# A change to a kernel

A Trainium2 kernel in Tile. Each change is traced through the code before it is run; then its result is given, and at the end why.

## The inputs

From the reference program:

~~~python
D_MODEL = 1024
BATCH = 1
SEQ = 512
DEPTH = 2
HEAD_DIM = 64
N_HEADS = D_MODEL // HEAD_DIM
D_FF = 4 * D_MODEL
DECAY_LORA = 64
AAA_LORA = 64
GATE_LORA = 160
N_SHIFT_MIX = 6
BLOCK_Q = 128
N_A_LAYERS = DEPTH // 2
N_B_LAYERS = DEPTH - N_A_LAYERS
NORM_EPS = 1e-6
GN_EPS = 64e-5
DEPTH_2 = 1
M_HEADS = 4
M_HEAD_DIM = 128
M_WIDTH = M_HEADS * M_HEAD_DIM
M_CHUNK = 128
CONV_WIDTH = 4
N_HEADS_2 = 8
N_KV_GROUPS = 2
N_REP = N_HEADS_2 // N_KV_GROUPS
N_HEAD_DIM = 64
N_WIDTH = N_HEADS_2 * N_HEAD_DIM
N_KV_WIDTH = N_KV_GROUPS * N_HEAD_DIM
CMP_BLOCK = 32
CMP_STRIDE = 16
CMP_HIDDEN = 2 * N_HEAD_DIM
SEL_BLOCK = 64
SEL_TOPK = 16
WINDOW = 512
NSA_Q_BLOCK = 64
REL_BUCKETS = 32
REL_MAX_DIST = 1024
N_BRANCH = 2
BRANCH_WIDTH = 512
D_FF_2 = -(-8 * D_MODEL // (3 * 256)) * 256
RMS_EPS = 1e-6
BIG = 1e9
IN_SIZES = (M_WIDTH, M_WIDTH, M_WIDTH, M_WIDTH, M_HEADS, M_HEADS,
            N_WIDTH, 6 * N_KV_WIDTH, 3 * N_HEADS_2, N_BRANCH * D_MODEL)
D_IN_TOTAL = sum(IN_SIZES)
def setup_inputs(seed=0):
    out = dict(first_inputs(seed))
    for name, value in second_inputs(seed + 1).items():
        if name != "x":
            out[name + "_2"] = value
    return out
def setup_inputs(seed=0):
    import zlib
    import numpy as np
    out = dict(_drawn_inputs(seed))
    spreads = {}
    factors = {'rwkv_w1': 8.0,
     'rwkv_w2': 8.0,
     'rwkv_a0': 4.129,
     'rwkv_a1': 4.284,
     'rwkv_a2': 4.305,
     'rwkv_k_k': 4.366,
     'rwkv_k_a': 3.219,
     'rwkv_lnx_w': 3.779,
     'rwkv_lnx_b': 8.0,
     'kv_norm_g': 4.382,
     'k_norm_g': 7.987,
     'attn_norm_g': 8.0,
     'q_norm_g': 8.0,
     'g_norm_mix_2': 7.857,
     'b_in_2': 3.533,
     'g_mlstm_head_2': 33.513,
     'pe_cmp_2': 5.161,
     'g_norm_ffn_2': 13.249,
     'g_final_2': 22.945}
    for name, (base, spread) in spreads.items():
        noise = np.random.default_rng([zlib.crc32(name.encode()), seed]).standard_normal(out[name].shape)
        drawn = base * np.exp(spread * noise) if base else spread * noise
        out[name] = __import__('jax').numpy.asarray(drawn.astype(out[name].dtype))
    for name, factor in factors.items():
        out[name] = (out[name] * factor).astype(out[name].dtype)
    return out
~~~

## The kernel

This version passes the check below. Parts that the changes do not touch are left out, as marked.

~~~python
from contextlib import ExitStack
import numpy as np
import concourse.bass as bass
import concourse.tile as tile
from concourse import mybir
F32 = mybir.dt.float32
F32R = mybir.dt.float32r
I32 = mybir.dt.int32
AF = mybir.ActivationFunctionType
OP = mybir.AluOpType
AX = mybir.AxisListType
PSUM = bass.MemoryType.PSUM
T, D, KT = 512, 1024, 8
# ... lines 14 to 18 left out
def _constants():
# ... lines 20 to 32 left out
    at = 0
    for name, a in parts.items():
        CONST[name] = (at, a.shape[1])
        at += a.shape[1]
    return np.concatenate(list(parts.values()), 1).astype(np.float32)
PV = {}
# ... lines 39 to 50 left out
def _vectors(i):
    cols, at = [], 0
    def put(name, v):
        nonlocal at
        c = v.reshape(-1, 128).T
        PV[name] = (at, c.shape[1])
        at += c.shape[1]
        cols.append(c)
# ... lines 59 to 69 left out
    b = np.split(i["b_in_2"][0], IN_AT[:-1])
# ... lines 71 to 83 left out
    return np.ascontiguousarray(np.concatenate(cols, 1))
def _cols(w, width=128, rows=128):
    k, m = w.shape
    return w.reshape(k // rows, rows, m // width, width).transpose(2, 1, 0, 3).reshape(m // width, rows, k // rows * width)
def _rows(w, n=512):
    k, m = w.shape
    e = 1024 // n
    return w.reshape(k // 128 // e, e, 128, m // n, n).transpose(3, 0, 2, 1, 4).reshape(-1, 128, 1024)
def _halves(w):
    return np.concatenate([_cols(h).reshape(4, 2, 128, 512).transpose(0, 2, 1, 3).reshape(4, 128, 1024)
                           for h in np.split(w, 2)])
def _layout(i):
# ... lines 96 to 102 left out
    g1 = i["rwkv_g1"][0]
    a["g1"] = np.concatenate([_cols(g1[:, :128]), _cols(g1[:, 128:], 32)], 2)[0]
# ... lines 105 to 108 left out
    for j in range(2):
        a[f"mlp_in{j}"] = _cols(i["mlp_w_in"][j])
        a[f"mlp_out{j}"] = np.concatenate([_cols(g) for g in np.split(i["mlp_w_out"][j], 4)])
# ... lines 112 to 117 left out
    w = np.split(i["w_in_2"][0], IN_AT[:-1], axis=1)
# ... lines 119 to 128 left out
    b = np.split(i["b_in_2"][0], IN_AT[:-1])
# ... lines 130 to 142 left out
class Core:
# ... lines 144 to 147 left out
    def pool(self, name, bufs=1, st=None, **k):
        return (st or self.st).enter_context(self.tc.tile_pool(name=name, bufs=bufs, **k))
    def setup(self):
# ... lines 151 to 153 left out
        self.wst = self.pool("wst", 3)
# ... lines 155 to 158 left out
        self.vec = self.const.tile(list(self.ins["vec"].shape), F32, name="vec")
        self.cst = self.const.tile(list(self.ins["cst"].shape), F32, name="cst")
    def c(self, name):
        at, n = CONST[name]
        return self.cst[:, at:at + n]
    def v(self, name, k):
        at, _ = PV[name]
        return self.vec[:, at + k:at + k + 1]
    def t(self, name, shape=None, dt=F32):
        return self.tmp.tile(shape or [128, T], dt, name=name, tag="t")
    def chunk(self, src, rows=128, cols=1024, pool=None, low=None):
        nc = self.nc
        w = self.wst.tile([128, 1024], F32, name="w")
        h, l = ((pool or self.wsp).tile([128, cols if pool else 1024], F32R, name=n) for n in ("wh", "wl"))
        w, h, l = (z[:rows, :cols] for z in (w, h, l))
        nc.sync.dma_start(out=w, in_=src)
        nc.scalar.activation(h, w, AF.Copy)
        n = cols // 2
        for eng, s in zip(low or (nc.vector, nc.gpsimd), (slice(0, n), slice(n, cols))):
            eng.tensor_tensor(l[:, s], w[:, s], h[:, s].bitcast(F32), op=OP.subtract)
        return h, l
    def split(self, h, l, src, eng=None):
        nc = self.nc
        nc.scalar.activation(h, src, AF.Copy)
        (eng or nc.vector).tensor_tensor(l, src, h.bitcast(F32), op=OP.subtract)
# ... lines 184 to 195 left out
    def fms(self, ws, xs, m=128):
        ps = [self.mm.tile([128, T], F32, name="p") for _ in ws]
        n = len(xs)
        for k, x in enumerate(xs):
            s = slice(k * m, (k + 1) * m)
            for p, w in zip(ps, ws):
                self.mul3(p[:m], (w[0][:, s], w[1][:, s]), x, k == 0, k == n - 1)
        return [p[:m] for p in ps]
    def rsqrt(self, y, x, w):
# ... lines 205 to 207 left out
        for _ in range(3):
# ... lines 209 to 211 left out
    def rms(self, pool, parts, col, row=None, n=T, adds=None):
        nc = self.nc
        acc, last = self.t("acc")[:, :n], None
        for k, x in enumerate(parts):
            if k == 0:
                nc.scalar.activation(acc, x, AF.Square)
            else:
                s = self.t("sq")[:, :n]
                nc.scalar.activation(s, x, AF.Square)
                if adds and k == KT - 1:
                    last = s
                else:
                    (adds or nc.vector).tensor_tensor(acc, acc, s, op=OP.add)
# ... lines 225 to 227 left out
        at = [(i, x) for x in (acc, last) if x is not None for i in range(n)]
# ... lines 229 to 248 left out
    def rwkv(self):
# ... lines 250 to 252 left out
        R = self.pool("rw", st=st)
# ... lines 254 to 258 left out
        gh = R.tile([128, 2, T], F32R, name="gh")
        gl = R.tile([128, 2, T], F32R, name="gl")
        sr = ExitStack()
        R2 = self.pool("rw2", st=sr)
        AR = R2.tile([128, 8, 8, 2, 64], F32, name="AR")
# ... lines 264 to 268 left out
        XH = X.tile([128, KT, T], F32R, name="XH")
        XL = X.tile([128, KT, T], F32R, name="XL")
# ... lines 271 to 274 left out
        ps = ExitStack()
        sm = self.pool("sm", 4, st=ps, space=PSUM)
        land = [AR[:, k].rearrange("p a b c -> p (a b c)")[:, :T] for k in range(KT)]
        xT = ins["xT"].rearrange("(k p) t -> k p t", p=128)
        wa = self.wst.tile([128, 1024], F32, name="w")
# ... lines 280 to 288 left out
        by = W0.tile([128, 2, 8, 2], F32, name="by")
        at = PV["rwkv_norm_g"][0]
# ... lines 291 to 298 left out
        at = PV["w0"][0]
        half = self.vec[:, at:at + 16]
        nc.gpsimd.tensor_scalar(half, half, 0.5, None, op0=OP.mult)
        at = PV["k_a"][0]
# ... lines 303 to 312 left out
        def wa_split(j):
            for e in range(2):
                wa_parts[j, e] = [W0.tile([128, 512], F32R, name=n, bufs=4) for n in ("wah", "wal")]
                self.split(*wa_parts[j, e], wa_x[j, e])
        inner = [sm.tile([128, T], F32, name="s") for _ in range(2)]
        hh = RV.tile([128, KT, T], F32R, name="hh", tag="V")
        def inner_term(k, eng=nc.gpsimd):
            h, l = hh[:, k], W0.tile([128, T], F32R, name="hl", bufs=7)
            self.split(h, l, land[k], eng)
# ... lines 322 to 334 left out
        E = mybir.EngineType
        order = tc.manual_schedule(engines={E.PE, E.Activation, E.DVE, E.Pool})
        order.__enter__()
# ... lines 338 to 344 left out
        cols = lambda n, at: ins["g1"][:, at:at + 8 * n]
        feed = [(ins[n][j], 1024) for n in ("wk", "wr") for j in range(8)]
        feed += [(cols(128, 0), 1024)] + [(ins["wv"][j], 1024) for j in range(8)] + [(ins["g2"][0:128], 1024)]
        feed = iter(feed)
        both = (nc.vector, nc.gpsimd)
        ahead, low = [], [both]
        def fetch(*_):
            w = ahead.pop() if ahead else None
            for src, n in feed:
                ahead.append(self.chunk(src, cols=n, low=low[0]))
                break
            return w
        low[0] = (nc.vector, nc.vector)
        fetch()
        low[0] = both
# ... lines 360 to 365 left out
        def outer_weight(x, name, j):
            w, x = self.wst.tile([128, 1024], F32, name="w"), x.rearrange("p a t -> p (a t)")
# ... lines 368 to 371 left out
            outer_w.append(x)
# ... lines 373 to 376 left out
        class Mix:
            def __init__(self, p, by=nc.scalar, low=both):
                self.p, self.by, self.low, self.a = p, by, low, {}
                self.less = mu[1] if p == 2 else om[:, p // 2]
            def scaled(self, k):
                if k >= KT:
                    return
                self.a[k] = a = Y.tile([128, T], F32, name="mixa", bufs=3)
                x, g = H[:, k, 1:T + 1], self.less[:, k:k + 1]
                if self.by is nc.scalar:
                    nc.scalar.activation(a, x, AF.Copy, scale=g)
                else:
                    nc.gpsimd.tensor_scalar(a, x, g, 0.0, op0=OP.mult, op1=OP.add)
            def added(self, k, eng=nc.vector):
                a, g = self.a[k], core.v("mu", self.p * 8 + k)
                if eng is nc.vector:
                    eng.scalar_tensor_tensor(a, H[:, k, 0:T], g, a, op0=OP.mult, op1=OP.add)
                else:
                    b = Y.tile([128, T], F32, name="mixa", bufs=3)
                    nc.scalar.activation(b, H[:, k, 0:T], AF.Copy, scale=g)
                    eng.tensor_tensor(a, a, b, op=OP.add)
            def split(self, k, between=lambda: None):
                a = self.a.pop(k)
                nc.scalar.activation(XH[:, k], a, AF.Copy)
                between()
                self.low[k % 2].tensor_tensor(XL[:, k], a, XH[:, k].bitcast(F32), op=OP.subtract)
        core = self
        def banks(n=4):
            return [self.mm.tile([128, T], F32, name="p") for _ in range(n)]
        def four(ps, head):
            at = [(k, m) for m in range(4) for k in range(2)] if head else [(k, m) for k in range(2) for m in range(4)]
            at += [(k, m) for k in range(2, 6) for m in range(4)] + [(k, m) for m in range(4) for k in range(6, 8)]
            for n, (k, m) in enumerate(at):
# ... lines 410 to 412 left out
                self.mul3(ps[m], (w[0][:, s], w[1][:, s]), xs[k], k == 0, k == KT - 1)
                yield
        def take(steps, n):
            for _ in range(n):
                next(steps, None)
        th_h, th_l = {}, []
        def outer_input(j):
            hs = slice(64 * j, 64 * j + 64)
            x = wa[hs]
            if j == 0:
                nc.scalar.activation(x, x, AF.Tanh)
                th_l.append(self.t("th_l", dt=F32R))
# ... lines 425 to 434 left out
        def weigh(m):
            E, R, L = AR[:, m, :, 0, :], AR[:, m, :, 1, :], self.t("L")
            K, B = KB[:, m, :, 0, :], KB[:, m, :, 1, :]
# ... lines 438 to 453 left out
            nc.vector.tensor_copy(E[:, :, 1:], R[:, :, :63])
# ... lines 455 to 471 left out
        def normed(m):
# ... lines 473 to 478 left out
            kk3, E, B = c64(V[:, m]), AR[:, m, :, 0, :], KB[:, m, :, 1, :]
            nc.vector.tensor_tensor(V[:, m], V[:, m], n, op=OP.mult)
            nc.gpsimd.tensor_tensor(B, B, kk3, op=OP.mult)
            nc.vector.tensor_tensor(E, E, kk3, op=OP.mult)
# ... lines 483 to 493 left out
        order.__exit__(None, None, None)
        order = tc.manual_schedule(engines={E.PE})
        order.__enter__()
        wa, u = self.t("wa"), self.t("u")
        x = Mix(2, low=(nc.vector, nc.vector))
        shift(0)
        shift(1)
        x.scaled(0)
        p4 = banks()
        dense = four(p4, False)
        for k in range(KT):
            x.scaled(k + 1)
            x.added(k)
            x.split(k, lambda: shift(k + 2))
            take(dense, 4 if k < 6 else 0)
            if k == 2:
# ... lines 510 to 515 left out
                KB = self.pool("rk", st=sk).tile([128, 8, 8, 2, 64], F32, name="KB")
                V = RV.tile([128, KT, T], F32, name="V")
                A3 = V.rearrange("p m (c t) -> p (m c) t", t=64)
            if k == 3:
                outer_weight(gh, "w2", 0)
            if k == 4:
                outer_weight(gl, "a2", 1)
# ... lines 523 to 529 left out
        for m, p in enumerate(p4):
            take(dense, 2)
# ... lines 532 to 536 left out
        dense = four(p4, True)
        x = Mix(0, by=nc.gpsimd)
        def mixes(*ks):
            for k in ks:
                x.added(k)
                x.split(k)
                x.scaled(k + 2)
        def plan(*slots):
            for n, f in slots:
                take(dense, n)
                f()
        plan((2, lambda: (squared(0), go(0))),
             (4, lambda: (squared(1), go(0, 1))),
             (3, lambda: (summed(0), squared(2), go(0, 1), x.scaled(0), x.scaled(1))),
             (4, lambda: (summed(1), squared(3), go(2), mixes(0))),
             (3, lambda: (summed(2), go(1, 2), mixes(1))),
             (4, lambda: (summed(3), go(1, 2, 3), mixes(2))),
             (2, lambda: (rooted(0), go(2, 3))),
             (2, lambda: (mixes(3, 4))))
        for m, p in enumerate(p4):
            take(dense, 2)
            keyed(4 + m, p)
            squared(4 + m)
            if m == 1:
                go(3)
            if m == 2:
                mixes(5)
            if m == 3:
                go(3)
        p4 = banks()
        dense = four(p4, True)
        plan((2, lambda: (mixes(6, 7), normed(0))),
             (3, lambda: (summed(4), normed(1), go(4))),
             (3, lambda: (summed(5), tril(0), go(4))),
             (2, lambda: (summed(6), normed(2), go(4, 5))),
             (2, lambda: (summed(7), tril(1), go(4, 5))),
             (3, lambda: (rooted(4), normed(3), go(5, 6))),
             (3, lambda: (go(5, 6, 7), tril(2))),
             (2, lambda: (tril(3), go(6, 7))),
             (4, lambda: (normed(4), go(6, 7))))
        for m, p in enumerate(p4):
            take(dense, 2)
            received(m, p)
            if m == 1:
                go(7)
            if m == 3:
                normed(5)
        p4 = banks()
        dense = four(p4, True)
        x = Mix(5)
        plan((1, lambda: normed(6)),
             (1, lambda: tril(4)),
             (1, lambda: normed(7)),
             (1, lambda: tril(5)),
             (1, lambda: tril(6)),
             (3, lambda: (tril(7), x.scaled(0), x.scaled(1))))
        N = self.xt.rearrange("p a b -> p (a b)").rearrange("p (t s) -> p t s", s=64)
        idn = self.c("ident")
        both_copy = (lambda out, x: nc.scalar.activation(out, x, AF.Copy), nc.vector.tensor_copy)
        def flip(src, dst, b):
            q = sm.tile([128, 4, 128], F32, name="s")
            for j in range(4):
                nc.tensor.transpose(q[:64, j], src(4 * b + j), idn)
            for o in range(2):
                both_copy[(b + o) % 2](dst(slice(o * 64, o * 64 + 64), slice(4 * b, 4 * b + 4)),
                                       q[:64, :, o * 64:o * 64 + 64])
        for b in range(16):
            flip(lambda t: A3[:, :, t], lambda o, t: N[o, t, :], b)
            if b % 3 == 2:
                take(dense, 1)
            if b == 8:
                mixes(0, 1)
        flat = self.xt.rearrange("p a b -> p (a b)")
        def blocks(t, n, c, m):
            return bass.AP(tensor=flat.tensor, offset=flat.offset + t * 64 + c,
                           ap=[list(flat.ap[0]), [32 * 65, 2], [64, n], [1, m]])
        def substitution():
            for s in range(1, 31):
                n = 31 - s
                w = sub[:, :2 * n * s].rearrange("p (x a b) -> p x a b", x=2, b=s)
                nc.vector.tensor_tensor(w, blocks(s + 1, n, s, 1).to_broadcast([128, 2, n, s]),
                                        blocks(s, 1, 0, s).to_broadcast([128, 2, n, s]), op=OP.mult)
# ... lines 619 to 655 stand in the diff
                p4 = p.rearrange("p (m o n) -> p m o n", o=2, n=64)
                for e in range(2):
                    for o in range(2):
                        dst = V4[o * 64:o * 64 + 64, 2 * i + e, 4 * cb:4 * cb + 4]
                        src = p4[e * 64:e * 64 + 64, :, o]
                        if o == e and cb:
                            nc.vector.tensor_copy(dst, src)
# ... lines 663 to 670 stand in the diff
        order.__exit__(None, None, None)
        order = tc.manual_schedule(engines={E.PE})
        order.__enter__()
        sy.close()
        su = ExitStack()
        UP = self.pool("ru", st=su)
        Ti = H.rearrange("p k t -> p (k t)")[:, :4096].rearrange("p (i t) -> p i t", t=64)
        U = UP.tile([128, 64, 32], F32, name="U")
        def flips():
            for b in range(8):
                flip(lambda x: N[:, :, x], lambda o, x: U[o, :, x].rearrange("p i t -> p t i"), b)
                yield
            for b in range(16):
                flip(lambda t: N[:, t, :], lambda o, t: Ti[o, :, t].rearrange("p i t -> p t i"), b)
                yield
        def first(b):
            q = sm.tile([128, 16, 32], F32, name="s")
            g = self.t("g", [128, 16, 32])
            for j in range(16):
                i = b * 16 + j
                for o in (0, 64):
                    lo = slice(o + 32, o + 64)
                    nc.tensor.matmul(q[o:o + 32, j], lhsT=U[lo, i], rhs=Ti[lo, i, 32:], start=True, stop=True)
            for e, o in enumerate((0, 64)):
                both_copy[e](g[o:o + 32], q[o:o + 32])
            return g
        def second(b, g):
            r = sm.tile([128, 16, 32], F32, name="s")
            for j in range(16):
                i = b * 16 + j
                for o in (0, 64):
                    hi = slice(o, o + 32)
                    nc.tensor.matmul(r[hi, j], lhsT=U[hi, i], rhs=g[hi, j], start=True, stop=True)
            for e, o in enumerate((0, 64)):
                both_copy[e](Ti[o:o + 32, b * 16:b * 16 + 16, 32:], r[o:o + 32])
        dense = values(1)
        w, gb = self.wst.tile([128, 1024], F32, name="w")[:96], self.wst.tile([128, 1024], F32R, name="w")[:96]
        nc.sync.dma_start(out=w, in_=ins["g2"][128:160].unsqueeze(0).to_broadcast([3, 32, 1024]))
        nc.scalar.activation(gb, w, AF.Copy)
        nc.gpsimd.tensor_tensor(gb[64:96], w[64:96], gb[64:96].bitcast(F32), op=OP.subtract)
        for n, _ in enumerate(flips()):
            if n % 2:
                next(dense)
        g = []
        for n, b in enumerate((0, 1, -1, 2, -2, 3, -3)):
            take(dense, 3)
            if b < 0:
                second(-1 - b, g[-1 - b])
            else:
                g.append(first(b))
        for _ in dense:
            pass
        sx.close()
        sc = ExitStack()
        C1 = self.pool("rc", st=sc, side="right")
        C2 = self.pool("rc2", 2, st=sc, side="right")
        lw_t = C1.tile([128, 8, 64], F32, name="lw_t")
        lb_t = C1.tile([128, 8, 64], F32, name="lb_t")
        nc.sync.dma_start(out=lw_t, in_=ins["lnx"][0])
        nc.sync.dma_start(out=lb_t, in_=ins["lnx"][1])
        G = self.xt
        ga = fetch()
        at = PV["r_k"][0]
        rk = self.vec[:, at:at + 8, None]
        halves = [(m, slice(o, o + 64)) for m in range(8) for o in (0, 64)]
        b8 = lambda a: a[:, :, None].to_broadcast([128, 8, 64])
        st8 = [128, 8, 64]
        half_of = (slice(0, 64), slice(64, 128))
        new = lambda: sm.tile(st8, F32, name="s")
        stack = [128, 8, 2, 64]
        def left(c, XA):
            x = C2.tile(st8, F32, name="x", bufs=1)
            for j in range(2):
                q = self.mm.tile([128, 4, 128], F32, name="q", tag="p")
                for m, s in halves[8 * j:8 * j + 8]:
                    nc.tensor.matmul(q[s, m - 4 * j], lhsT=KB[s, m, c, 0],
                                     rhs=AR[s, m, c].rearrange("p a t -> p (a t)"), start=True, stop=True)
                ms = slice(4 * j, 4 * j + 4)
                mask = self.c("both")[:, None, :].to_broadcast([128, 4, 128])
                nc.vector.tensor_tensor(x[:, ms], q[:, :, :64], mask[:, :, :64], op=OP.mult)
# ... lines 751 to 768 left out
        def gate(c):
            p = self.mm.tile([128, T], F32, name="p")
            s = slice(c * 128, c * 128 + 128)
            self.mul3(p, (ga[0][:, s], ga[1][:, s]), (gh[:, 0], gl[:, 0]), True, False)
            nc.tensor.matmul(p, lhsT=gb[:, s], rhs=gh[:96, 1], start=False, stop=True)
# ... lines 774 to 819 left out
        def gated(m, eng, cs):
            z, ts = self.t("z"), slice(cs.start * 64, cs.stop * 64)
            nc.vector.tensor_tensor(c64(z)[:, cs], V4[:, cs, m], c64(G[:, m])[:, cs], op=OP.mult)
            self.split(OH[:, m, ts], OL[:, m, ts], z[:, ts], eng)
# ... lines 824 to 906 left out
        def added(m, p):
            xr = self.t("xr")
            nc.sync.dma_start(out=xr, in_=xT[m])
            nc.vector.tensor_tensor(self.xt[:, m], p, xr, op=OP.add)
# ... lines 911 to 917 left out
        for a in ps2:
            onto(*a, slice(384, 512))
            added(*a[:2])
        for m in range(2, 8):
            p = self.mm.tile([128, T], F32, name="p")
            onto(m, p, self.chunk(ins["wo"][m]), slice(0, 512))
            added(m, p)
        order.__exit__(None, None, None)
# ... lines 926 to 928 left out
        ps.close()
        st.close()
    def mlp(self, j):
# ... lines 932 to 935 left out
        XH = M.tile([128, KT, T], F32R, name="XH")
        XL = M.tile([128, KT, T], F32R, name="XL")
        R2 = M.tile([128, T], F32, name="R2")
        xs = self.scaled(XH, XL, f"mlp_norm_g{j}")
        self.ntag = "n"
        norm = self.residual(self.pool("nm", 2, st=st, space=PSUM), R2)
        w1, w2 = ins[f"mlp_in{j}"], ins[f"mlp_out{j}"]
        ng = w1.shape[0] // G
        hid = {}
        def up(g):
            hh = Hd.tile([128, G, T], F32R, name="hh")
            hl = Hd.tile([128, G, T], F32R, name="hl")
            hid[g] = [(hh[:, k], hl[:, k]) for k in range(G)]
            for m in range(G):
                p = self.fm(self.chunk(w1[g * G + m]), xs)
                r = self.t("r")
                nc.scalar.activation(r, p, AF.Relu)
                nc.vector.tensor_tensor(r, r, r, op=OP.mult)
                self.split(hh[:, m], hl[:, m], r)
                if g == 0 and m in (1, 3, 5):
                    next(norm, None)
        def down(g):
            h = hid.pop(g)
            for m in range(8):
                p = self.fm(self.chunk(w2[g * 8 + m]), h)
                d = self.t("d")
                nc.vector.tensor_tensor(d, p, R2, op=OP.mult)
                nc.vector.tensor_tensor(self.xt[:, m], self.xt[:, m], d, op=OP.add)
        up(0)
        nc.vector.tensor_tensor(R2, R2, R2, op=OP.mult)
        for g in range(1, ng):
            up(g)
            down(g - 1)
        down(ng - 1)
        st.close()
    def scaled(self, XH, XL, gain):
        nc = self.nc
        for k in range(KT):
            g = self.v(gain, k)
            nc.scalar.activation(XH[:, k], self.xt[:, k], AF.Copy, scale=g)
            nc.vector.scalar_tensor_tensor(XL[:, k], self.xt[:, k], g, XH[:, k].bitcast(F32),
                                           op0=OP.mult, op1=OP.subtract)
        return [(XH[:, k], XL[:, k]) for k in range(KT)]
    def fm_steps(self, w, xs, done, base=0):
        if not isinstance(w, tuple):
            w = self.chunk(w)
        p = self.mm.tile([128, T], F32, name="p")
        n = len(xs)
        for k, x in enumerate(xs):
            s = slice(base + k * 128, base + k * 128 + 128)
            self.mul3(p, (w[0][:, s], w[1][:, s]), x, k == 0, k == n - 1)
            yield
        done(p)
    def begin(self, srcs, x, n):
        parts = []
        for src in srcs:
            w = self.chunk(src)
            for e in range(2):
                p = self.mm.tile([128, T], F32, name="p")
                parts.append((w, e, p))
                for k in range(n - 1):
                    s = slice(512 * e + 128 * k, 512 * e + 128 * k + 128)
                    self.mul3(p, (w[0][:, s], w[1][:, s]), x(k), k == 0, False)
                    yield
        def end():
            for w, e, p in parts:
                s = slice(512 * e + 128 * (n - 1), 512 * e + 128 * n)
                self.mul3(p, (w[0][:, s], w[1][:, s]), x(n - 1), False, True)
                yield p
        self.ends = end()
    def tm_steps(self, w, cb, xs, done, n=512, between=None):
        ps = [self.mm.tile([128, n], F32, name="p", tag="p") for _ in range(4)]
        per = 1024 // n
        nch = KT // per
        for j in range(nch):
            if between:
                between(j)
            h, l = w() if callable(w) else self.chunk(w[cb * nch + j])
            for i in range(4):
                ts = slice(i * 128, i * 128 + 128)
                for e in range(per):
                    k = j * per + e
# ... lines 1018 to 1025 stand in the diff
    def log_sigmoid(self, f, n):
        nc = self.nc
        a = self.t("lsa")[:n]
        nc.scalar.activation(a, f, AF.Abs)
        nc.scalar.activation(a, a, AF.Exp, scale=-1.0)
        nc.scalar.activation(a, a, AF.Ln, bias=self.c("ones")[:n, 0:1])
        nc.vector.scalar_tensor_tensor(f, f, 0.0, a, op0=OP.min, op1=OP.subtract)
    def fox(self):
        nc, tc, ins = self.nc, self.tc, self.ins
        st, sx, sf, ps = ExitStack(), ExitStack(), ExitStack(), ExitStack()
        self.small = self.pool("small", 2, st=st)
        X = self.pool("fxs", st=sx, side="right")
        F = self.pool("fx", st=sf)
        QK = self.pool("qk", 8, st=sf)
        Dr = self.pool("fd", st=sf, space=bass.MemoryType.DRAM)
        pS = self.pool("pS", 2, st=ps, space=PSUM)
        pT = self.pool("pT", 1, st=ps, space=PSUM)
        pO = self.pool("pO", 1, st=ps, space=PSUM)
        XH = X.tile([128, KT, T], F32R, name="XH")
        XL = X.tile([128, KT, T], F32R, name="XL")
        qk = [QK.tile([128, 2, T], F32, name="qk") for _ in range(KT)]
        V = F.tile([128, 4, D], F32, name="V")
        row = F.tile([128, T], F32, name="row")
        col = F.tile([128, 4], F32, name="col")
        ct = F.tile([128, 4, 16], F32, name="ct")
        fb = F.tile([16, 1], F32, name="fb")
        gq = F.tile([128, KT], F32, name="gq")
        nc.sync.dma_start(out=fb, in_=ins["f_bias"])
        at = PV["q_norm_g"][0]
        nc.vector.tensor_scalar(gq, self.vec[:, at:at + 8], 0.125, None, op0=OP.mult)
        at = PV["k_norm_g"][0]
        gk = self.vec[:, at:at + 8]
        sz = ExitStack()
        Z = self.pool("fz", 4, st=sz)
        A2 = self.pool("fa2", 2, st=sz)
        idn = self.c("ident")
        self.ntag = "t"
        norm = self.residual(pT, row, col)
        def values(cb, between=None):
            def done(i, p):
                nc.scalar.activation(V[:, i, cb * 512:cb * 512 + 512], p, AF.Copy, scale=col[:, i:i + 1])
            return self.tm_steps(ins["kvw"], 2 + cb, xs, done, between=between)
        def heads(w, cb, j, gain, between):
            zs = [None] * 4
            ss = self.small.tile([128, 4, 8], F32, name="ss")
            def done(i, p):
                z = zs[i] = Z.tile([128, 8, 64], F32, name="z")
                nc.scalar.activation(z, p.rearrange("p (h n) -> p h n", n=64), AF.Copy, scale=col[:, i:i + 1])
                sq = self.t("sq", [128, 8, 64])
                nc.gpsimd.tensor_tensor(sq, z, z, op=OP.mult)
                nc.vector.tensor_reduce(ss[:, i], sq, axis=AX.X, op=OP.add)
            yield from self.tm_steps(w, cb, xs, done, between=between)
            rn = self.small.tile([128, 4, 8], F32, name="rn4")
            rw = self.small.tile([128, 4, 8], F32, name="rw4")
            nc.vector.tensor_scalar(ss, ss, 1.0 / 64, NORM_EPS, op0=OP.mult, op1=OP.add)
            self.rsqrt(rn, ss, rw)
            for i in range(4):
                nc.vector.tensor_tensor(zs[i], zs[i], rn[:, i, :, None].to_broadcast([128, 8, 64]), op=OP.mult)
            def turn():
                for m in range(4):
                    q = pT.tile([128, T], F32, name="t")
                    for i in range(4):
                        nc.tensor.transpose(q[:, i * 128:i * 128 + 128],
                                            zs[i][:, 2 * m:2 * m + 2].rearrange("p h n -> p (h n)"), idn)
                    nc.scalar.activation(qk[cb * 4 + m][:, j], q, AF.Copy, scale=gain[:, cb * 4 + m:cb * 4 + m + 1])
                    yield
            return turn()
        def whole(it):
            try:
                while True:
                    next(it)
            except StopIteration as e:
                return e.value
        def forget():
            f = self.t("f")[:16]
            p = self.fm(self.chunk(ins["wf"], cols=128), xs, 16)
            nc.vector.tensor_tensor(f, p, row[:16], op=OP.mult)
            nc.vector.tensor_scalar(f, f, fb, None, op0=OP.add)
            self.log_sigmoid(f, 16)
            cc = self.t("cc")[:16]
# ... lines 1106 to 1132 left out
        def attention(m):
# ... lines 1134 to 1142 left out
            def sums(i, pt):
                if i == 0:
                    out.append(pO.tile([128, T], F32, name="o"))
# ... lines 1146 to 1151 left out
                if i == 3:
                    x = QK.tile([128, 2, T], F32R, name="qk")
                    xo.append((x[:, 0], x[:, 1]))
                    self.split(x[:, 0], x[:, 1], o)
# ... lines 1156 to 1180 left out
        late = lambda it: lambda j: [next(it, None) for _ in range(2)] if j > 1 else None
        xs = self.scaled(XH, XL, "attn_norm_g")
# ... lines 1183 to 1185 left out
        xs = self.scaled(XH, XL, "kv_norm_g")
        k0 = whole(heads(ins["kvw"], 0, 1, gk, late(q1)))
        cc = forget()
        v0 = values(0, late(k0))
        for _ in range(20):
# ... lines 1191 to 1193 left out
        def rest():
            k1 = yield from heads(ins["kvw"], 1, 1, gk, None)
            v = values(1)
            for n, _ in enumerate(v):
                yield
                if n in (15, 19, 23, 27):
                    next(k1)
            for m in range(4):
                yield from onto(0, m)
            yield from self.begin(ins["awo"][4:6], lambda k: xo[4 + k], 4)
        order = tc.manual_schedule(engines={mybir.EngineType.PE})
        order.__enter__()
        for _ in stack(0):
            pass
        self.weave((s for m in range(8) for s in attention(m)), rest(),
# ... lines 1209 to 1211 left out
        order.__exit__(None, None, None)
# ... lines 1213 to 1215 left out
        ps.close()
# ... lines 1217 to 1219 left out
    def weave(self, attention, dense, rates, lag=4):
        late, then = [], None
        for turn, n in zip(attention, rates):
            late.append(turn)
            for e in range(max(n, 1)):
                if e < n:
                    next(dense, None)
# ... lines 1227 to 1230 left out
        for turn in late:
# ... lines 1232 to 1234 left out
            next(dense, None)
        then()
        for _ in dense:
# ... lines 1238 to 1248 left out
    def turn(self, z, PT, pT):
        nc = self.nc
        q = pT.tile([128, T], F32, name="t")
        n = z.shape[1]
# ... lines 1253 to 1256 left out
    def mixers(self):
        nc, tc, ins = self.nc, self.tc, self.ins
        st, sm, sl, ps = ExitStack(), ExitStack(), ExitStack(), ExitStack()
# ... lines 1260 to 1263 left out
        pS = self.pool("pS", 2, st=ps, space=PSUM)
        pT = self.pool("pT", 1, st=ps, space=PSUM)
        pO = self.pool("pO", 1, st=ps, space=PSUM)
        XH = X.tile([128, KT, T], F32R, name="XH")
        XL = X.tile([128, KT, T], F32R, name="XL")
# ... lines 1269 to 1280 left out
        L = self.pool("lm", st=sm)
# ... lines 1282 to 1289 left out
        xs = self.scaled(XH, XL, "g_norm_mix")
# ... lines 1291 to 1312 left out
        p = self.fm(self.chunk(ins["w_small"], cols=768), xs, 96)
        next(norm, None)
        at = PV["conv"][0]
# ... lines 1316 to 1319 left out
        at = PV["b_merge"][0]
        nc.vector.tensor_scalar(hm, self.vec[:, at:at + 16], 0.5, None, op0=OP.mult)
        at = PV["b_nq"][0]
# ... lines 1323 to 1370 left out
        at = 0
        for n, w in (("mv", 512), ("mo", 512), ("vv", 256), ("gh", 512)):
# ... lines 1373 to 1393 left out
        def mo(i, p):
# ... lines 1395 to 1398 left out
            nc.gpsimd.tensor_tensor(o, o, h4(rows["gh"]), op=OP.mult)
# ... lines 1400 to 1414 left out
        def nsa_inputs():
# ... lines 1416 to 1418 left out
            def kv(j, p):
# ... lines 1420 to 1422 left out
                if j < 2:
                    cmp.append(self.compress(Z, k, j, c2[:, j], kc, vc))
# ... lines 1425 to 1428 left out
            def values(i, p):
                nc.vector.scalar_tensor_tensor(vv[:, i], p, col[:, i:i + 1], rows["vv"], op0=OP.mult, op1=OP.add)
            for j in range(4):
                yield from self.fm_steps(ins["w_kv"][j], xs, lambda p, j=j: kv(j, p))
            for j in range(4):
                for n, _ in enumerate(self.fm_steps(ins["w_nq"][j], xs, lambda p, j=j: query(j, p))):
# ... lines 1435 to 1437 left out
            yield from self.tm_steps(ins["w_vv"], 0, xs, values, 256)
        def mlstm(h):
            q = pS.tile([128, T], F32, name="s")
            nc.tensor.matmul(q, lhsT=idn[:4, h:h + 1].to_broadcast([4, 128]), rhs=nn, start=True, stop=True)
            E = L2.tile([128, 4, 128], F32, name="E")
            for c in range(4):
                nc.vector.tensor_scalar(E[:, c], q[:, ch[c]], tm[:, c, h:h + 1], 0.0, op0=OP.subtract, op1=OP.max)
            nc.scalar.activation(E, E, AF.Exp, scale=-1.0)
            nc.gpsimd.tensor_tensor(E, E, self.c("upper")[:, None, :].to_broadcast([128, 4, 128]), op=OP.mult)
# ... lines 1447 to 1456 left out
            nc.vector.tensor_tensor(E, E, r3(q), op=OP.mult)
# ... lines 1458 to 1468 left out
            qs = [pS.tile([128, 2, 256], F32, name="s") for _ in range(2)]
            r = pO.tile([128, 3, 130], F32, name="o")
            for c in range(4):
                nc.tensor.matmul(qs[c // 2][:, c % 2, :130], lhsT=E[:, c], rhs=Va[:, c, h], start=True, stop=True)
# ... lines 1473 to 1502 left out
        dense = nsa_inputs()
        order = tc.manual_schedule(engines={mybir.EngineType.PE})
        order.__enter__()
        for slot, n in (((0,), 7), ((0, 1), 7), ((0,), 7), ((0, 1), 7), ((1, 2), 7), ((0, 1, 2), 7), ((2, 3), 7),
# ... lines 1507 to 1509 left out
            for _ in range(n):
                next(dense, None)
        for _ in dense:
            pass
        order.__exit__(None, None, None)
# ... lines 1515 to 1545 left out
        def compressed(i):
            n = 8 * i + 7
            qs = [pS.tile([128, 4, 32], F32, name="s") for _ in range(2)]
# ... lines 1549 to 1577 left out
        def attention(r):
# ... lines 1579 to 1583 left out
            def sums(i, b, pt):
                if i + b == 0:
                    out.append(pO.tile([128, T], F32, name="o"))
# ... lines 1587 to 1594 left out
                if i == 3 and b == 1:
                    if r < 2:
                        nc.scalar.activation(Y[:, 4 + r], out[0], AF.Copy)
                    else:
                        self.split(XH[:, 4 + r], XL[:, 4 + r], out[0])
# ... lines 1600 to 1612 left out
        def merges():
# ... lines 1614 to 1620 left out
            for k in range(6):
                self.split(XH[:, k], XL[:, k], Y[:, k])
# ... lines 1623 to 1629 left out
        dense = merges()
        order = tc.manual_schedule(engines={mybir.EngineType.PE})
        order.__enter__()
        for _ in range(20):
            next(dense)
        turns = []
        for i in range(4):
            turns.append(compressed(i))
            for _ in range(6):
                next(dense)
            if i:
                turns.pop(0)()
        for _ in range(4):
            next(dense)
        turns.pop(0)()
        self.weave((s for r in range(4) for s in attention(r)), dense, [2] * 52 + [1] * 12)
# ... lines 1646 to 1651 left out
        def branch(j, p):
# ... lines 1653 to 1655 left out
            self.split(OH[:, j], OL[:, j], a)
        for j, p in enumerate(self.ends):
            branch(j, p)
        order.__exit__(None, None, None)
        wo = []
        for m in range(2, 4):
            w = self.chunk(ins["w_branch"][4 + m])
            for e in range(2):
                p = self.fm(w, xs[4:], base=512 * e)
                if m == 3:
                    with tc.high_priority():
                        wo.append(self.chunk(ins["w_out"][e]))
                branch(2 * m + e, p)
        po = [self.mm.tile([128, T], F32, name="p") for _ in range(2)]
# ... lines 1670 to 1679 left out
        ps.close()
        st.close()
    def compress(self, L, k, j, c2, kc, vc):
# ... lines 1683 to 1693 left out
        at = PV["pe"][0] + 16 * j
# ... lines 1695 to 1698 left out
        for e in range(2):
            w = self.wst.tile([128, 1024], F32, name="w")
# ... lines 1701 to 1727 left out
    def ffn(self, out):
# ... lines 1729 to 1735 left out
        XH = M.tile([128, KT, T], F32R, name="XH")
        XL = M.tile([128, KT, T], F32R, name="XL")
        xs = self.scaled(XH, XL, "g_norm_ffn")
# ... lines 1739 to 1742 left out
        def up(g, n):
# ... lines 1744 to 1747 left out
            for m in range(n):
# ... lines 1749 to 1760 left out
                self.split(hh[:, m], hl[:, m], z)
        def down(g, n):
            h = hid.pop(g)
            for m in range(8):
                p = self.fm(self.chunk(ins[f"w_down{g}"][m], cols=n * 128), h)
# ... lines 1766 to 1775 left out
        ws = [self.chunk(ins["w_down2"][m], cols=768, pool=M) for m in range(8)]
        h = hid.pop(2)
        n = T // 2
        order = tc.manual_schedule(engines={mybir.EngineType.PE})
        order.__enter__()
# ... lines 1781 to 1809 left out
        for _ in normed(slice(n, T), nc.vector, ahead):
            pass
        order.__exit__(None, None, None)
        st.close()
def kernel(**inputs):
# ... lines 1815 to 1818 left out
    ins = {n: nc.dram_tensor("in_" + n, a.shape, mybir.dt.from_np(a.dtype), kind="ExternalInput").ap()
# ... lines 1820 to 1833 left out
~~~

## The check

Each version is built for the chip and then run in the instruction-level simulator with its race detector on. The run must end, and the outputs must be finite and agree with the reference within bounds. A version can fail by a data race, a semaphore race, a deadlock, NaN or inf, wrong values, a read of memory that it has not written, or a refusal by the build. The simulator fills memory that was never written with NaN and refuses most reads of bytes that still belong to an earlier tile. Tile gives a tile its slot at its first write; tiles of one tag take their slots in the order in which the code first writes them, while other ready work may be reordered; a deadlock over slots is found when the kernel is built.

## Change 1, to the kernel above

~~~diff
--- before.py
+++ after.py
@@ -619,37 +619,67 @@
                 nc.vector.tensor_tensor(blocks(s + 1, n, 0, s), blocks(s + 1, n, 0, s), w, op=OP.add)
                 yield
         solve = substitution()
+        order.__exit__(None, None, None)
+        order = tc.manual_schedule(engines={E.PE, E.Activation, E.DVE, E.Pool})
+        order.__enter__()
         take(solve, 2)
-        take(dense, 11)
-        mixes(2, 3, 4, 5)
+        for n, k in ((3, 2), (3, 3), (3, 4), (2, 5)):
+            take(dense, n)
+            x.added(k)
+            x.split(k)
+            if k < 5:
+                x.scaled(k + 2)
+            take(solve, 1)
+        w, h = self.wst.tile([128, 1024], F32, name="w")[:, :256], self.t("g1", dt=F32R)
+        nc.sync.dma_start(out=w, in_=cols(32, 1024))
+        low[0] = (nc.vector, nc.vector)
         for m, p in enumerate(p4):
             take(dense, 2)
             received(4 + m, p)
             take(solve, 1)
-        take(dense, 32)
-        low[0] = (nc.vector, nc.vector)
-        mixes(6, 7)
-        w, h = self.wst.tile([128, 1024], F32, name="w")[:, :256], self.t("g1", dt=F32R)
-        nc.sync.dma_start(out=w, in_=cols(32, 1024))
-        self.split(h[:, :256], h[:, 256:], w)
+            if m == 0:
+                self.split(h[:, :256], h[:, 256:], w)
+            if m == 2:
+                x.scaled(6)
+                x.scaled(7)
+        for k in (6, 7):
+            x.added(k)
+            x.split(k)
         g1 = [(128, fetch()), (32, (h[:, :256], h[:, 256:]))]
         g1 = [(n, w, p[:n]) for (n, w), p in zip(g1, banks(2))]
         y = Mix(3, low=(nc.gpsimd, nc.gpsimd))
+        adds = (nc.vector, nc.gpsimd)
         for k, x in enumerate(xs):
             for n, w, p in g1:
                 s = slice(k * n, k * n + n)
                 self.mul3(p, (w[0][:, s], w[1][:, s]), x, k == 0, k == KT - 1)
-            y.scaled(k)
-            y.added(k, (nc.vector, nc.gpsimd)[k % 2])
-            y.split(k)
-            take(solve, 2)
+            if k > 2:
+                y.split(k - 3)
+            if k < 5:
+                y.scaled(k)
+                y.added(k, adds[k % 2])
+            take(solve, 1)
+        s2 = []
         for j, (n, w, p) in enumerate(g1):
             s = self.t("th")[:n]
             nc.scalar.activation(s, p, AF.Tanh, scale=0.5)
             nc.vector.tensor_scalar(s, s, 0.5, 0.5, op0=OP.mult, op1=OP.add)
-            self.split(gh[:n, j], gl[:n, j], s, nc.gpsimd)
-        nc.scalar.activation(gh[32:64, 1], gl[:32, 1].bitcast(F32), AF.Copy)
-        nc.scalar.activation(gh[64:96, 1], gh[:32, 1].bitcast(F32), AF.Copy)
+            s2.append(s)
+            take(solve, 1)
+        def rest():
+            for k in range(5, KT):
+                y.scaled(k)
+                y.added(k, adds[k % 2])
+                yield
+                y.split(k)
+                yield
+            for j, s in enumerate(s2):
+                n = s.shape[0]
+                self.split(gh[:n, j], gl[:n, j], s, nc.gpsimd)
+                yield
+            nc.scalar.activation(gh[32:64, 1], gl[:32, 1].bitcast(F32), AF.Copy)
+            nc.scalar.activation(gh[64:96, 1], gh[:32, 1].bitcast(F32), AF.Copy)
+        rest = rest()
         V4 = V.rearrange("p k t -> p (k t)").rearrange("p (c m n) -> p c m n", m=8, n=64)
         def values(cb):
             def done(i, p):
@@ -663,8 +693,9 @@
                         else:
                             nc.scalar.activation(dst, src, AF.Copy)
             return self.tm_steps(fetch, cb, xs, done)
-        for _ in values(0):
+        for n, _ in enumerate(values(0)):
             take(solve, 1)
+            take(rest, n % 2)
         for _ in solve:
             pass
         nc.gpsimd.memset(flat[:, 0:4096:65], 1.0)
@@ -1018,8 +1049,8 @@
                     s = slice(e * n, e * n + n)
                     self.mul3(ps[i], (xs[k][0][:, ts], xs[k][1][:, ts]), (h[:, s], l[:, s]), k == 0, k == KT - 1)
                     yield
-        for i in range(4):
-            done(i, ps[i])
+                if j == nch - 1:
+                    done(i, ps[i])
     def tm(self, *args, **kw):
         for _ in self.tm_steps(*args, **kw):
             pass
~~~

### Trace

1. Hunks in diff order.
   - Hunk 1a pins PE, Activation, DVE and Pool instead of PE alone, and respreads `dense`, `x.added/split/scaled` and `solve`.
   - Hunk 1b moves the 32-column g1 load (`wst`, tag `w`) and its split (`self.t("g1")`), and sets `low[0]` earlier.
   - Hunk 1c delays `y.split` by three trips in the g1 loop, on pool `Y`, tag `mixa`, `bufs=3`, and on XH/XL.
   - Hunk 1d holds two `th` tiles in `s2` and adds generator `rest`, which writes XH/XL 5 to 7, gh and gl.
   - Hunk 2 interleaves `rest` with `values(0)`.
   - Hunk 3 calls `done(i, ps[i])` inside the last j trip of `tm_steps`.

2. Hunk 1a, `dense`: is XH[:, k] overwritten before the old mix has been read? `four(p4, True)` has 32 steps: 8 for k=0,1, then four each for k=2..5, then 8 for k=6,7. The `plan` takes 1+1+1+1+1+3 = 8, and b = 2,5,8,11,14 take 5, so 13 are done. Then +3 = 16 before split(2), whose reads are steps 9-12. +3 = 19 comes before split(3), with reads 13-16. +3 = 22 comes before split(4), with reads 17-20. +2 = 24 comes before split(5), with reads 21-24. The p4 loop then takes 8 for a total of 32, and splits 6 and 7 come after it. No trip loses an old value. The removed `take(dense, 32)` acted on a generator already at 32, so it did nothing.

3. Hunk 1a, `scaled`: which indices are prepared? `mixes(0, 1)` leaves a[2] and a[3]. k=2 makes 4, k=3 makes 5, and k=4 satisfies `if k < 5` and makes 6. At m == 2 the code calls `x.scaled(6)` again, then `x.scaled(7)`. The first a[6] is written and never read, and its release depends only on its own write. The second holds the same numbers because H is unchanged in these lines. Slots at that point: at most old a6 (finished), new a6 and a7. Wasteful, but it does not block and the value is right.

4. Hunk 1b: `h` is filled at m == 0 from `w`, loaded by the `dma_start` above it. `g1` uses `h` later under the same name. `cols(32, 1024)` gives 256 columns and the slice is `:256`. Its operands are those of the removed lines, SBUF on both sides, so the split is unaltered apart from its time. The buffer count of tag `t` lies in left-out lines, so nothing is claimed about it.

5. Hunk 1c, the slots of `mixa`. `scaled` writes `a = Y.tile(..., name="mixa", bufs=3)`. `added` with an engine other than `nc.vector` writes a second tile, `b = Y.tile(..., name="mixa", bufs=3)`. Explicit tags elsewhere (`name="q", tag="p"` beside `name="p"`) show that the name serves as the tag when none is given. So a and b share three slots. `y` has `by=nc.scalar`, so every a and every b is first written by Activation.
   - k=0: a0, added on DVE. Live: a0.
   - k=1: a1, then `adds[1]` is `nc.gpsimd`, so b1. Live: a0, a1, b1, which is exactly three. b1 ends with the Pool add.
   - k=2: a2 can take b1's slot. Added on DVE. Live: a0, a1, a2.
   - k=3: `y.split(0)` runs first and ends a0. `y.scaled(3)` puts a3 in that slot. Then `y.added(3, adds[1])` asks for b3 while a1, a2 and a3 are live.

6. Can b3 get a slot? a3 is still needed by the very add that consumes b3, and by split(3) later. a1 ends with `y.split(1)`, reached at k=4 (`k - 3 = 1`). a2 ends with split(2) at k=5. split(1) begins with `nc.scalar.activation(XH[:, k], a, AF.Copy)`, on Activation. b3's first write is also `nc.scalar.activation(b, ...)`, earlier in code order on that same engine.

7. May the scheduler lift split(1) above b3's write? Hunk 1a replaced the schedule with `manual_schedule(engines={E.PE, E.Activation, E.DVE, E.Pool})`, and the next `order.__exit__` stands after the `memset` of `flat`, beyond this loop. Activation's order is thus the code's order. The cycle is: b3's write waits for a release of a1; a1's release needs split(1)'s Activation copy; that copy stands behind b3's write. With Activation unpinned the copy could have gone ahead, because it depends only on added(1) and PE's read of XH[:, 1]. Here it cannot.

8. Could the count in step 5 be too high? Step 5 assumes the most favourable slot choice, any free slot. A rotating choice would stop even sooner, since a2 would wish for a0's slot before split(0). Leftover x tiles were all popped by splits 6 and 7 before the loop. Before the change, scaled, added and split of one k were adjacent, so at most a and b were held. The lag of three raises the peak to four tiles at k=3, against three slots.

9. Hunk 1d and 2, `rest`: is XH[:, 5] ready when `values(0)` reads it? `tm_steps` with n=512 has per = 2, nch = 4, hence 32 yields, and odd n gives 16 resumes. `rest` needs nine: n=1 scaled/added 5, n=3 split 5, n=7 split 6, n=11 split 7, n=13 and n=15 gh/gl, n=17 the two copies. k=5 is first read at yield 17, and k=6 at yield 24. All written in time, and extra resumes meet `next(steps, None)`. The gh rows 32:96 are copied after gl[:32, 1] is written. In program order this hunk is sound.

10. Hunk 3: `done(i, ps[i])` sits outside the e loop, under j = 3. Bank i has its last matmul with k = 7, `k == KT - 1`, before the call. The four accumulators are separate PSUM tiles, and two live tiles never share a bank, so evacuating bank i while PE fills bank i+1 meets the Trainium skill's PSUM rule against two engines in one bank and quadrant. `heads` reads `zs` and `ss` only after the generator ends. V4 writes now come earlier than before, but A3's transposes were issued before `values(0)`.

11. Weighing. The dense order, the rest interleave and the early `done` hold up. The duplicate scaled(6) is harmless. The lag in the g1 loop asks for a fourth `mixa` tile at k=3 with Activation pinned, on every schedule. Slot deadlocks are found at build time, before any simulation. Remaining doubt is how strictly pinning holds Activation's order. Forecast: a deadlock over the slots of `mixa`, reported when the kernel is built.

Verdict before the run: it deadlocks (chance of passing: 9 in 100).

### Result

The version deadlocked.

~~~text
DeadlockException: Deadlock detected!
Tile w_1874 (needed by I-1877, InstDMACopy from kernel.py::174) is waiting for a slot of tag 'w' (without tag= or offset=, a tile's tag is its name) of pool 'wst' (bufs=3); all of that tag's slots are held by w_1736, w_1795, w_1841.
Tile mixa_1674 (needed by I-1675, InstActivation from kernel.py::396) is waiting for a slot of tag 'mixa' (without tag= or offset=, a tile's tag is its name) of pool 'ry' (bufs=3); all of that tag's slots are held by mixa_1646, mixa_1659, mixa_1672.
If the tiles on a line above must be live at the same time, raise bufs= for their tag or give some of them another tag.
  line 1853, in kernel: with tile.TileContext(nc) as tc:
~~~

## Trying a fix

Steps 5 to 7 found this fault. mixa_1674, written by I-1675, is b3; mixa_1646, mixa_1659 and mixa_1672 are a1, a2 and a3. The w_1874 line follows from it: w_1736, w_1795 and w_1841 are chunks whose Activation copies stand behind I-1675. A lag of two needs no fourth slot.

~~~diff
--- before.py
+++ after.py
@@ -654,6 +654,6 @@
                 s = slice(k * n, k * n + n)
                 self.mul3(p, (w[0][:, s], w[1][:, s]), x, k == 0, k == KT - 1)
-            if k > 2:
-                y.split(k - 3)
+            if 1 < k < 7:
+                y.split(k - 2)
             if k < 5:
                 y.scaled(k)
~~~

Split(1) now precedes b3, leaving a2, a3 and b3 in three slots; trip 1 also peaks at three. Trips 2 to 6 still split 0 to 4, so `rest` starts at 5 unchanged, and each XH write follows its reads. No space is added. The w chunks should drain once Activation moves. The risk is a second fault in the four-engine order, perhaps over tag `t`, whose count is left out. Chance of passing: 82 in 100.

The patched version passed the check.

The run bears out the cause: with the lag at two, both waiting lines are gone, so the `w` line needed no mending of its own. The patch cures the fault and gives up one trip of the lag in `y.split`. Raising `bufs=3` for `mixa` at both printed places could keep that trip, but the room in the pool is not shown. No run tested the other hunks alone, and the patched version was not run on a chip.

## Why change 1 failed

A tile of a full tag can be written only after an earlier one is released. If the release needs an instruction that stands later in the pinned order of the engine that makes the write, neither can go first. The rule comes from Tile's slots together with the order that `manual_schedule` fixes. Before the change, this loop split each k before the next `y.scaled`, holding at most a and b, and Activation was not pinned there.

On a chip. The build stops while the instructions are being ordered, so no program exists and nothing reaches a chip.

The trace in hindsight. Steps 5 to 7 decided it and hold. The result settles the doubt in step 11 about how strictly pinning holds Activation's order. It also shows a second waiting tag, `w`, that the trace did not follow. The duplicate `x.scaled(6)` of step 3, the `rest` interleave of step 9 and the early `done` of step 10 remain in the patched version, which passed. The buffer count of tag `t` in step 4 lies in left-out lines, and the trace claimed nothing about it.

To carry over. When a change delays a use of a rotating tile and also pins the engine that writes new tiles of that tag, count the live tiles of the tag trip by trip, temporaries of the same name included. Where the count would pass `bufs` at a first write, some older tile must be releasable without any later instruction of that engine, directly or through another engine. Here the last reader of a1 is Pool's subtract in `split(1)`, and it waits for the Activation copy that stands behind b3's write.
